# A change to a kernel

A Trainium2 kernel in Tile for eight cores. Each change is traced through the code before it is run; then its result is given, and at the end why.

## The inputs

From the reference program:

~~~python
D_MODEL = 1024
BATCH = 1
SEQ = 1024
DEPTH = 1
CTX_LEN = 256
GRID_W = 64
ATTN_HEADS = 4
ATTN_HEAD_DIM = 64
ATTN_V_DIM = 2 * ATTN_HEAD_DIM
ATTN_QK_W = ATTN_HEADS * 2 * ATTN_HEAD_DIM
ATTN_V_W = ATTN_HEADS * ATTN_V_DIM
CONV_W = 512
CONV_K = 3
MIX_W = ATTN_V_W + CONV_W
PROJ_W = 2 * ATTN_QK_W + ATTN_V_W + 3 * CONV_W
Q_BLOCK = 128
ROPE_BASE = 10000.0
ROT_AXIS = ATTN_HEAD_DIM // 2
N_EXPERTS = 16
CAP_FACTOR = 2
D_EXPERT = 1024
EPS = 1e-6
kernel_name = "hybrid_diffattn_shortconv_ecmoe_dit"
_drawn_inputs = setup_float32
def setup_float32(seed: int = 0) -> dict:
    key = jax.random.key(0)
    ks = jax.random.split(key, 24)
    f32 = jnp.float32
    nrm = lambda k, shape, s: jax.random.normal(k, shape, f32) * s
    gain = lambda k: 1.0 + 0.05 * jax.random.normal(k, (DEPTH, D_MODEL), f32)
    return {
        "x": nrm(ks[0], (BATCH, SEQ, D_MODEL), 1.0),
        "c": nrm(ks[1], (BATCH, D_MODEL), 1.0),
        "ctx": nrm(ks[2], (BATCH, CTX_LEN, D_MODEL), 1.0),
        "c_ctx": nrm(ks[3], (D_MODEL,), 1.0),
        "w_ada": nrm(ks[4], (DEPTH, D_MODEL, 6 * D_MODEL), 0.5 * D_MODEL ** -0.5),
        "b_ada": nrm(ks[5], (DEPTH, 6 * D_MODEL), 0.01),
        "norm_pre_mix": gain(ks[6]),
        "norm_post_mix": gain(ks[7]),
        "norm_pre_ffn": gain(ks[8]),
        "norm_post_ffn": gain(ks[9]),
        "w_in": nrm(ks[10], (DEPTH, D_MODEL, PROJ_W), D_MODEL ** -0.5),
        "conv_w": nrm(ks[11], (DEPTH, CONV_K, CONV_W), CONV_K ** -0.5),
        "lambda_q1": nrm(ks[12], (DEPTH, ATTN_HEAD_DIM), 0.1),
        "lambda_k1": nrm(ks[13], (DEPTH, ATTN_HEAD_DIM), 0.1),
        "lambda_q2": nrm(ks[14], (DEPTH, ATTN_HEAD_DIM), 0.1),
        "lambda_k2": nrm(ks[15], (DEPTH, ATTN_HEAD_DIM), 0.1),
        "subln_g": 1.0 + 0.05 * jax.random.normal(ks[16], (DEPTH, ATTN_V_DIM), f32),
        "w_out": nrm(ks[17], (DEPTH, MIX_W, D_MODEL), MIX_W ** -0.5),
        "w_router": nrm(ks[18], (DEPTH, D_MODEL, N_EXPERTS), D_MODEL ** -0.5),
        "w_gate": nrm(ks[19], (DEPTH, N_EXPERTS, D_MODEL, D_EXPERT), D_MODEL ** -0.5),
        "w_up": nrm(ks[20], (DEPTH, N_EXPERTS, D_MODEL, D_EXPERT), D_MODEL ** -0.5),
        "w_down": nrm(ks[21], (DEPTH, N_EXPERTS, D_EXPERT, D_MODEL), D_EXPERT ** -0.5),
    }
def setup_float32(seed=0):
    import zlib
    import numpy as np
    out = dict(_drawn_inputs(seed))
    spreads = {}
    factors = {'norm_post_ffn': 3.813,
     'lambda_q1': 2.726,
     'lambda_q2': 8.0,
     'lambda_k2': 3.059,
     'subln_g': 3.413}
    for name, (base, spread) in spreads.items():
        noise = np.random.default_rng([zlib.crc32(name.encode()), seed]).standard_normal(out[name].shape)
        drawn = base * np.exp(spread * noise) if base else spread * noise
        out[name] = __import__('jax').numpy.asarray(drawn.astype(out[name].dtype))
    for name, factor in factors.items():
        out[name] = (out[name] * factor).astype(out[name].dtype)
    return out
def setup_inputs():
    return {k: jnp.asarray(v).astype(jnp.bfloat16) for k, v in setup_float32(0).items()}
~~~

## The kernel

This version passes the check below. Parts that the changes do not touch are left out, as marked.

~~~python
import math
import numpy as np
from concourse import mybir, bass
dt = mybir.dt
AX = mybir.AxisListType.X
ALU = mybir.AluOpType
AF = mybir.ActivationFunctionType
BF, FH, F32 = dt.bfloat16, dt.float16, dt.float32
M8 = ("core_a", "core_b", "hbm")
M4 = ("core_a", "core_b")
EPS = 1e-6
def input_shard_spec():
    return {
# ... lines 14 to 17 left out
        "b_ada": (None, M8),
        "conv_w": (None, None, M4),
    }
def _consts():
    p = np.arange(128)
    ident = np.eye(128)
    R = np.zeros((128, 128))
    for m in range(128):
        b = m % 64
        blk = b // 16
        src, sg = (m + 16, -1.0) if blk in (0, 2) else (m - 16, 1.0)
        R[src, m] = sg
    tri = (p[:, None] < p[None, :]).astype(np.float64)
    ones = np.ones((128, 128))
    iota = np.tile(np.arange(128) - 1000.0, (128, 1))
    mask = np.zeros((128, 4))
# ... lines 34 to 40 stand in the diff
    inv = 10000.0 ** (-np.arange(0, 32, 2) / 32.0)
    ar = row[:, None] * inv[None]
    ac = col[:, None] * inv[None]
    ang = np.concatenate([ar, ar, ac, ac], -1)
    cs = np.stack([np.cos(ang), np.sin(ang)], 0).transpose(0, 2, 1)
    cs = np.concatenate([cs, cs], 1).transpose(1, 0, 2)
    E = np.zeros((48, 16, 128))
# ... lines 48 to 50 left out
    return (c16, np.ascontiguousarray(cs).astype(np.float16), E.reshape(48, 2048).astype(np.float16),
            ident.astype(np.float32))
def kernel(tc, ins, outs):
    nc = tc.nc
    out = outs[0]
    G = [list(range(8))]
    V, S, P, T, D = nc.vector, nc.scalar, nc.gpsimd, nc.tensor, nc.sync
    c16_np, cs_np, e48_np, idf_np = _consts()
    c16_d = nc.inline_tensor(c16_np, name="cst16")
# ... lines 60 to 65 stand in the diff
    with tc.sbuf_pool(name="sb", bufs=1) as sb, tc.sbuf_pool(name="wk", bufs=2) as wk, \
            tc.psum_pool(name="pa", bufs=2) as pa, tc.psum_pool(name="pb", bufs=2) as pb, \
            tc.psum_pool(name="pc", bufs=2) as pc:
        def A(name):
            return pa.tile([128, 1024], F32, name=name, tag="a")
        def B(name):
            return pb.tile([128, 512], F32, name=name, tag="b")
        def C(name):
# ... lines 74 to 188 stand in the diff
                T.transpose(ptb[:, k, :], xn[:, i, k * 128:(k + 1) * 128], identb[:])
            dst = xT[:, :, 1 + i * 128:1 + (i + 1) * 128] if i < 8 else xcT[:, :, (i - 8) * 128:(i - 7) * 128]
            if i % 2 == 0:
# ... lines 192 to 349 stand in the diff
                        T.matmul(ps[:, 0:n1 - n0], lhsT=qf[r0:r0 + 64, qt * 128:(qt + 1) * 128], rhs=kT[r0:r0 + 64, n0:n1],
                                 start=True, stop=True)
                        V.reduce_max(mx3[:, m * 2 + ql, pi:pi + 1], ps[:, 0:n1 - n0], axis=AX)
            for m in range(2):
                V.reduce_max(mxp[:, m * 64 + 2 * qh:m * 64 + 2 * qh + 2], mx3[:, 2 * m:2 * m + 2, :], axis=AX)
            pmt = B("pmt")
            pmtb = pmt[:].bitcast(BF)[:, 0:128]
            T.transpose(pmtb, mxp[:], identb[:])
# ... lines 358 to 364 stand in the diff
                    kt = kp * 2 + k2
                    for m in range(2):
                        r0 = m * 64
                        T.matmul(st[:, m * 512 + k2 * 256:m * 512 + (k2 + 1) * 256], lhsT=kT[r0:r0 + 64, kt * 128:(kt + 1) * 128],
                                 rhs=qf[r0:r0 + 64, qh * 256:(qh + 1) * 256], start=True, stop=False)
                    for m in range(2):
                        r0 = m * 64
# ... lines 372 to 405 stand in the diff
            cc.wait_inc(cc.sems[0], inc, acquire=[rec[:]])
        gcol = sb.tile([128, 2, 8], F32, name="gcol")
        V.tensor_tensor(gcol[:, 0, :], mv[:, 16:24, 0], cols[:, 39:47], op=ALU.mult)
        V.tensor_tensor(gcol[:, 1, :], mv[:, 40:48, 0], cols[:, 47:55], op=ALU.mult)
        G12 = sb.tile([128, 2, 1024], FH, name="G12")
        for g in range(2):
            dg = sb.tile([128, 8, 128], FH, name="dg", tag=("ds1", "ds2")[g])
            for k in range(8):
                V.tensor_scalar(dg[:, k], ident, gcol[:, g, k:k + 1], None, op0=ALU.mult)
            pgx = A("pgx")
            for hf in range(2):
                T.matmul(pgx[:, hf * 512:(hf + 1) * 512], lhsT=ones, rhs=dg[:, hf * 4:(hf + 1) * 4].rearrange("p a b -> p (a b)"),
                         start=True, stop=True)
            S.copy(G12[:, g], pgx[:])
        s2 = sb.tile([128, 8], F32, name="s2v")
        V.scalar_tensor_tensor(s2[:], mv[:, 32:40, 0], 1.0, cols[:, 30:38], op0=ALU.add, op1=ALU.mult)
        sh2 = sb.tile([128, 8], F32, name="sh2v")
        V.tensor_copy(sh2[:], mv[:, 24:32, 0])
        wrs = sb.tile([128, 8, 16], F32, name="wrs")
        V.tensor_tensor(wrs[:], wr[:], s2[:].unsqueeze(2).broadcast_to([128, 8, 16]), op=ALU.mult)
        wrf = sb.tile([128, 8, 16], F32, name="wrf")
        V.tensor_copy(wrf[:], wr[:])
        sh2b = sb.tile([128, 8, 128], F32, name="sh2b", tag="t4y")
        V.tensor_copy(sh2b[:], sh2[:].unsqueeze(2).broadcast_to([128, 8, 128]))
        pbe = B("pbe")
        for k in range(8):
            T.matmul(pbe[:, 0:16], lhsT=sh2b[:, k], rhs=wrf[:, k], start=k == 0, stop=k == 7)
        be = sb.tile([128, 16], F32, name="be")
        V.tensor_copy(be[:], pbe[:, 0:16])
        pmx = A("pmx")
        for hf in range(2):
            for j in range(8):
                a_, hh = divmod(j, 4)
                T.matmul(pmx[:, hf * 512:(hf + 1) * 512], lhsT=rec[:, a_, 2 * hh:2 * hh + 2, :].rearrange("p r t -> p (r t)"),
                         rhs=wo[:, j, hf * 512:(hf + 1) * 512], start=j == 0, stop=j == 7)
        sm = sb.tile([128, 1], F32, name="sm")
        S.activation(junk[:], pmx[:], AF.Square, accum_out=sm[:])
        rm = sb.tile([128, 1], F32, name="rm")
        rms_rstd(rm[:], sm[:], 1024)
        ht = sb.tile([128, 1024], F32, name="ht", tag="t4y")
        hh_ = sb.tile([128, 1024], F32, name="hh", tag="t4h")
        V.scalar_tensor_tensor(ht[:], pmx[:], rm[:], G12[:, 0], op0=ALU.mult, op1=ALU.mult)
        V.tensor_tensor(hh_[:], ht[:], xown[:], op=ALU.add)
        hb = sb.tile([128, 1024], BF, name="hb", tag="kt")
        V.tensor_copy(hb[:], hh_[:])
        hall = sb.tile([128, 8, 1024], BF, name="hall", tag="s1")
        with tc.collective(replica_groups=G, shared_outs=[hall[:]], sems=1) as cc:
            inc = cc.remote_dma_broadcast_einops(hall[:], hb[:], remote_sem=cc.sems[0], repeat="R p f -> S p R f")
            cc.wait_inc(cc.sems[0], inc, acquire=[hall[:]])
        sh_ = sb.tile([128, 1], F32, name="ssh")
# ... lines 456 to 464 stand in the diff
        hT = sb.tile([128, 8, 128], F32, name="hT", tag="t4y")
        S.copy(hT[:].rearrange("p a b -> p (a b)"), pht[:])
        pl = B("pl")
        for k in range(8):
            T.matmul(pl[:, 0:16], lhsT=hT[:, k], rhs=wrs[:, k], start=k == 0, stop=k == 7)
        lg = sb.tile([128, 16], F32, name="lg")
        V.scalar_tensor_tensor(lg[:], pl[:, 0:16], pay2[:, 16:17], be[:], op0=ALU.mult, op1=ALU.add)
        nm = sb.tile([128, 1], F32, name="nm")
        V.tensor_reduce(nm[:], lg[:], axis=AX, op=ALU.max, negate=True)
        ex = sb.tile([128, 16], F32, name="ex")
        es = sb.tile([128, 1], F32, name="es")
        S.activation(ex[:], lg[:], AF.Exp, bias=nm[:], accum_out=es[:])
        V.reciprocal(es[:], es[:])
        V.tensor_scalar(pay2[:, 0:16], ex[:], es[:], None, op0=ALU.mult)
        b3 = sb.tile([128, 3, 16], BF, name="b3")
        r1 = sb.tile([128, 16], F32, name="r1")
        r2 = sb.tile([128, 16], F32, name="r2")
        V.tensor_copy(b3[:, 0], pay2[:, 0:16])
        V.tensor_tensor(r1[:], pay2[:, 0:16], b3[:, 0], op=ALU.subtract)
        V.tensor_copy(b3[:, 1], r1[:])
        V.tensor_tensor(r2[:], r1[:], b3[:, 1], op=ALU.subtract)
        V.tensor_copy(b3[:, 2], r2[:])
        pt3 = B("pt3")
        pt3b = pt3[:].bitcast(BF)[0:48, 0:128]
        T.transpose(pt3b, b3[:].rearrange("p a b -> p (a b)"), identb[:])
        V.tensor_copy(pay2[0:48, 20:84].bitcast(BF), pt3b)
        affr = sb.tile([128, 8, 84], F32, name="affr", tag="snd")
        with tc.collective(replica_groups=G, shared_outs=[affr[:]], sems=1) as cc:
            inc = cc.remote_dma_broadcast_einops(affr[:], pay2[:], remote_sem=cc.sems[0], repeat="R p f -> S p R f")
            cc.wait_inc(cc.sems[0], inc, acquire=[affr[:]])
        a2 = sb.tile([128, 2, 8], F32, name="a2")
        V.tensor_copy(a2[:], affr[:, :, bass.ds(pid * 2, 2)].rearrange("p r e -> p e r"))
# ... lines 497 to 500 left out
        affT = sb.tile([48, 8, 128], BF, name="affT")
        V.tensor_copy(affT[:], affr[0:48, :, 20:84].bitcast(BF))
        sel = sb.tile([128, 2, 8], FH, name="sel")
        NB = 4
        arow2 = sb.tile([128, 2, 1024], F32, name="arow2", tag="s6")
        for e in range(2):
            par_ = A("parow")
# ... lines 508 to 515 left out
            cmp_ = sb.tile([128, 8, NB * 128], BF, name="cmp", tag="cmp")
# ... lines 517 to 532 left out
        T.matmul(ppv, lhsT=tri, rhs=sel[:], start=True, stop=False)
        T.matmul(ppv, lhsT=ones, rhs=inc_[:, :, 0:8], start=False, stop=True)
# ... lines 535 to 546 left out
        for k in range(8):
# ... lines 548 to 551 left out
            V.tensor_scalar(xsT[:, k], pxs[:, 0:256], s2[:, k:k + 1], sh2[:, k:k + 1], op0=ALU.mult, op1=ALU.add)
        yo = sb.tile([128, 2, 2, 1024], BF, name="yo", tag="s6")
        yb, OT = yo[:, 0], yo[:, 1]
        for e in range(2):
            hTe = sb.tile([128, 8, 128], BF, name="hTe", tag=f"hte{e}")
            for fq in range(2):
                pgt = B("pgt")
                put = C("put")
# ... lines 560 to 567 left out
                sl_ = sb.tile([128, 512], F32, name="sl", tag=("sl0", "sl1")[fq])
                S.activation(sl_[:], pgt[:], AF.Silu)
                V.tensor_tensor(hTe[:, fq * 4:(fq + 1) * 4].rearrange("p a b -> p (a b)"), sl_[:], put[:], op=ALU.mult)
            py = A("py")
            for hf in range(2):
                for f in range(8):
                    T.matmul(py[:, hf * 512:(hf + 1) * 512], lhsT=hTe[:, f], rhs=wd[e][:, f, hf * 512:(hf + 1) * 512],
                             start=f == 0, stop=f == 7)
            S.copy(yb[:, e, 0:512], py[:, 0:512])
            V.tensor_copy(yb[:, e, 512:1024], py[:, 512:1024])
            po_ = B("poT")
            pob = po_[:].bitcast(BF)
            for i in range(8):
                T.transpose(pob[:, i * 128:(i + 1) * 128], OHg[:, e, i], identb[:])
            V.tensor_copy(OT[:, e], pob)
        snd2 = sb.tile([128, 8, 1024], BF, name="snd2", tag="s1")
        for i in range(8):
            pf = A("pf")
            for hf in range(2):
                for e in range(2):
                    T.matmul(pf[:, hf * 512:(hf + 1) * 512], lhsT=OT[:, e, i * 128:(i + 1) * 128],
                             rhs=yb[:, e, hf * 512:(hf + 1) * 512], start=e == 0, stop=e == 1)
            S.copy(snd2[:, i, 0:512], pf[:, 0:512])
            V.tensor_copy(snd2[:, i, 512:1024], pf[:, 512:1024])
        ff = sb.tile([128, 1024], BF, name="ff", tag="ds1")
# ... lines 593 to 598 stand in the diff
        rms_rstd(rf[:], sf[:], 1024)
        ht2 = sb.tile([128, 1024], F32, name="ht2", tag="t4y")
        V.scalar_tensor_tensor(ht2[:], ff[:], rf[:], G12[:, 1], op0=ALU.mult, op1=ALU.mult)
        ob = sb.tile([128, 1024], BF, name="ob", tag="ds2")
        V.tensor_tensor(ob[:], ht2[:], hh_[:], op=ALU.add)
        oall = sb.tile([128, 8, 1024], BF, name="oall", tag="s7")
        with tc.collective(replica_groups=G, shared_outs=[oall[:]], sems=1) as cc:
            inc = cc.remote_dma_broadcast_einops(oall[:], ob[:], remote_sem=cc.sems[0], repeat="R p f -> S p R f")
            cc.wait_inc(cc.sems[0], inc, acquire=[oall[:]])
        D.dma_start(out=out[0].rearrange("(r p) f -> p r f", p=128), in_=oall[:])
~~~

## The check

Each version is built for the chip and then run in the instruction-level simulator with its race detector on. The run must end, and the outputs must be finite and agree with the reference within bounds. A version can fail by a data race, a semaphore race, a deadlock, NaN or inf, wrong values, a read of memory that it has not written, or a refusal by the build. The simulator fills memory that was never written with NaN and refuses most reads of bytes that still belong to an earlier tile. Tile gives a tile its slot at its first write; tiles of one tag take their slots in the order in which the code first writes them, while other ready work may be reordered; a deadlock over slots is found when the kernel is built.

## Change 1, to the kernel above

~~~diff
--- before.py
+++ after.py
@@ -34,7 +34,7 @@
     for q in range(128):
         if q % 64 < 4:
             mask[q, q % 64] = 1.0
-    c16 = np.concatenate([ident, R, tri, ones, iota, mask, np.zeros((128, 4))], 1).astype(np.float16)
+    c16 = np.concatenate([ident, R, tri, ones, iota, mask, np.tile(np.array([0.0, 1.0, 1.0, 0.0]), (128, 1))], 1).astype(np.float16)
     rows = 16
     row = np.repeat(np.arange(rows), 64).astype(np.float64)
     col = np.tile(np.arange(64), rows).astype(np.float64)
@@ -60,6 +60,9 @@
     cs_d = nc.inline_tensor(cs_np, name="cstrope")
     e48_d = nc.inline_tensor(e48_np, name="cste48")
     idf_d = nc.inline_tensor(idf_np, name="cstidf")
+    def after(late, early):
+        tc.add_manual_dep(late.ins, early.ins.name, mybir.DependencyInfo(mybir.DependencyClass.Sync, mybir.DependencyReason.DATA),
+                          reason="issue order")
     pid = nc.partition_id()
     h = pid // 2
     par = pid % 2
@@ -74,115 +77,115 @@
             return pc.tile([128, 512], F32, name=name, tag="c")
         vec = sb.tile([64, 128], BF, name="vec")
         V.memset(vec[:], 0.0)
-        D.dma_start(out=vec[0:8, :], in_=ins["c"][0, :].rearrange("(k p) -> k p", p=128))
-        D.dma_start(out=vec[8:16, :], in_=ins["c_ctx"][:].rearrange("(k p) -> k p", p=128))
-        D.dma_start(out=vec[16:22, :], in_=ins["b_ada"][0, :].rearrange("(k p) -> k p", p=128))
-        D.dma_start(out=vec[22:30, :], in_=ins["norm_pre_mix"][0, :].rearrange("(k p) -> k p", p=128))
-        c16 = sb.tile([128, 648], FH, name="c16")
-        D.dma_start(out=c16[:], in_=c16_d[:, :])
         s2t = sb.tile([128, 8192], BF, name="s2t", tag="s2")
         wada = s2t[:, 0:6144].rearrange("p (k n) -> p k n", k=8)
         xcT = s2t[:, 6144:8192].rearrange("p (k n) -> p k n", k=8)
+        c16 = sb.tile([128, 648], FH, name="c16")
+        S.dma_start(out=vec[0:8, :], in_=ins["c"][0, :].rearrange("(k p) -> k p", p=128))
+        S.dma_start(out=vec[8:16, :], in_=ins["c_ctx"][:].rearrange("(k p) -> k p", p=128))
+        D.dma_start(out=c16[:, 0:128], in_=c16_d[:, 0:128])
         wsrc = ins["w_ada"][0].rearrange("(k p) n -> p k n", p=128)
-        D.dma_start(out=wada[:, 0:4], in_=wsrc[:, 0:4])
-        D.dma_start(out=wada[:, 4:8], in_=wsrc[:, 4:8])
+        for k in range(0, 8, 2):
+            D.dma_start(out=wada[:, k:k + 2], in_=wsrc[:, k:k + 2])
         xown = sb.tile([128, 1024], BF, name="xown")
         D.dma_start(out=xown[:], in_=ins["x"][0, bass.ds(pid * 128, 128), :])
+        S.dma_start(out=vec[16:22, :], in_=ins["b_ada"][0, :].rearrange("(k p) -> k p", p=128))
+        S.dma_start(out=vec[22:30, :], in_=ins["norm_pre_mix"][0, :].rearrange("(k p) -> k p", p=128))
         S.dma_start(out=vec[30:38, :], in_=ins["norm_pre_ffn"][0, :].rearrange("(k p) -> k p", p=128))
         S.dma_start(out=vec[38:39, :], in_=ins["subln_g"][:, :])
         S.dma_start(out=vec[39:47, :], in_=ins["norm_post_mix"][0, :].rearrange("(k p) -> k p", p=128))
         S.dma_start(out=vec[47:55, :], in_=ins["norm_post_ffn"][0, :].rearrange("(k p) -> k p", p=128))
         S.dma_start(out=vec[55:58, :], in_=ins["conv_w"][0, :, :])
+        lam4 = sb.tile([128, 4, 64], BF, name="lam4")
         xn = sb.tile([128, 10, 1024], BF, name="xn", tag="s1")
-        for i in range(0, 8, 2):
-            D.dma_start(out=xn[:, i:i + 2], in_=ins["x"][0, i * 128:(i + 2) * 128, :].rearrange("(i p) d -> p i d", p=128))
-        D.dma_start(out=xn[:, 8:10], in_=ins["ctx"][0].rearrange("(i p) d -> p i d", p=128))
         wraw = sb.tile([128, 8, 6, 128], BF, name="wraw", tag="s3")
         wi = ins["w_in"][0].rearrange("(k p) (s n) -> p k s n", p=128, n=512)
-        for s in (1, 0, 2, 3, 4, 5):
-            D.dma_start(out=wraw[:, :, s, :], in_=wi[:, :, s, bass.ds(h * 128, 128)])
-        cs = sb.tile([128, 2, 1024], FH, name="cs", tag="cmp")
-        S.dma_start(out=cs[:], in_=cs_d[:, :, :])
-        cso = sb.tile([128, 2, 8, 64], FH, name="cso", tag="sl0")
-        cs_v = cs_d[:, :, :].rearrange("p a (c t) -> p a c t", t=128)
-        for a_ in range(2):
-            D.dma_start(out=cso[:, a_], in_=cs_v[:, a_, :, bass.ds(par * 64, 64)])
+        def load_x(i):
+            return D.dma_start(out=xn[:, i:i + 2], in_=ins["x"][0, i * 128:(i + 2) * 128, :].rearrange("(i p) d -> p i d", p=128))
+        def load_w(s):
+            return D.dma_start(out=wraw[:, :, s, :], in_=wi[:, :, s, bass.ds(h * 128, 128)])
+        load_x(0)
+        load_x(2)
+        gated = [load_x(4), load_x(6)]
+        load_w(1)
+        D.dma_start(out=c16[:, 128:648], in_=c16_d[:, 128:648])
+        load_w(0)
+        D.dma_start(out=xn[:, 8:10], in_=ins["ctx"][0].rearrange("(i p) d -> p i d", p=128))
+        cs = sb.tile([128, 2, 1088], FH, name="cs", tag="cmp")
+        D.dma_start(out=cs[:, :, 0:1024], in_=cs_d[:, :, :])
+        for s in (2, 4, 5, 3):
+            load_w(s)
+        for j, nme in enumerate(("lambda_q1", "lambda_k1", "lambda_q2", "lambda_k2")):
+            D.dma_start(out=lam4[:, j, :], in_=ins[nme][0:1, :].broadcast_to([128, 64]))
         e48 = sb.tile([48, 256], FH, name="e48")
         D.dma_start(out=e48[:], in_=e48_d[:, bass.ds(pid * 256, 256)])
         idf = sb.tile([128, 128], F32, name="idf")
         D.dma_start(out=idf[:], in_=idf_d[:, :])
-        lam4 = sb.tile([128, 4, 64], BF, name="lam4")
-        for j, nme in enumerate(("lambda_q1", "lambda_k1", "lambda_q2", "lambda_k2")):
-            S.dma_start(out=lam4[:, j, :], in_=ins[nme][0:1, :].broadcast_to([128, 64]))
         wr = sb.tile([128, 8, 16], BF, name="wr")
-        S.dma_start(out=wr[:], in_=ins["w_router"][0].rearrange("(k p) e -> p k e", p=128))
+        D.dma_start(out=wr[:], in_=ins["w_router"][0].rearrange("(k p) e -> p k e", p=128))
         wo = sb.tile([128, 8, 1024], BF, name="wo", tag="s7")
-        D.dma_start(out=wo[:], in_=ins["w_out"][0].rearrange("(k p) n -> p k n", p=128))
+        for k in range(0, 8, 2):
+            D.dma_start(out=wo[:, k:k + 2], in_=ins["w_out"][0].rearrange("(k p) n -> p k n", p=128)[:, k:k + 2])
         wg, wu, wd = [], [], []
         def load_experts():
             for e in range(2):
                 for lst, nm, tags in ((wg, "w_gate", (None, "s3")), (wu, "w_up", (None, "s4")), (wd, "w_down", ("s2", "s5"))):
                     w_ = sb.tile([128, 8, 1024], BF, name=f"{nm}{e}", tag=tags[e] or f"{nm}{e}")
                     lst.append(w_)
-                    for kk in range(0, 8, 4):
-                        D.dma_start(out=w_[:, kk:kk + 4], in_=ins[nm][0, e, kk * 128:(kk + 4) * 128, :].rearrange("(k p) f -> p k f", p=128))
+                    for kk in range(0, 8, 2):
+                        i_ = D.dma_start(out=w_[:, kk:kk + 2], in_=ins[nm][0, e, kk * 128:(kk + 2) * 128, :].rearrange("(k p) f -> p k f", p=128))
+                        if len(chunks) >= 2:
+                            after(i_, chunks[-2])
+                        chunks.append(i_)
+        chunks = []
         ident, Rm, tri, ones, iota, mask = (c16[:, 0:128], c16[:, 128:256], c16[:, 256:384], c16[:, 384:512],
                                             c16[:, 512:640], c16[:, 640:644])
         identb = sb.tile([128, 128], BF, name="identb")
         V.tensor_copy(identb[:], ident)
-        negh = sb.tile([128, 1], F32, name="negh")
-        V.memset(negh[:], -0.5)
-        posh = sb.tile([128, 16], F32, name="posh")
-        V.memset(posh[:], 0.5)
-        neghw = sb.tile([128, 16], F32, name="neghw")
-        V.memset(neghw[:], -0.5)
+        epst = sb.tile([128, 1], F32, name="epst")
+        V.memset(epst[:], EPS)
         negones = sb.tile([128, 128], BF, name="negones")
-        V.memset(negones[:], -1.0)
+        P.memset(negones[:], -1.0)
         onesb = sb.tile([128, 1], BF, name="onesb")
-        V.memset(onesb[:], 1.0)
-        def rms_rstd(dst, ssq, n):
-            m = wk.tile([128, 1], F32, name="ms", tag="ms")
-            V.tensor_scalar(m[:], ssq, 1.0 / n, EPS, op0=ALU.mult, op1=ALU.add)
-            P.tensor_tensor(dst, m[:], negh[:], op=ALU.pow)
+        P.memset(onesb[:], 1.0)
+        def rms_rstd(dst, ssq, n, w=1):
+            m = sb.tile([128, w], F32, name=f"ms{nc_[0]}")
+            nc_[0] += 1
+            S.activation(m[:], ssq, AF.Ln, bias=epst[:], scale=1.0 / n)
+            S.activation(dst, m[:], AF.Exp, scale=-0.5)
+        nc_ = [0]
         pv = B("pv")
-        pvb = pv[:].bitcast(BF)[:, 0:64]
-        T.transpose(pvb, vec[:], identb[0:64, 0:64])
+        pvb = pv[:].bitcast(BF)[:, 0:16]
+        T.transpose(pvb, vec[0:16, :], identb[0:16, 0:16])
+        csil = sb.tile([128, 2, 8], FH, name="csil")
+        S.activation(csil[:].rearrange("p a b -> p (a b)"), pvb, AF.Silu)
+        S.preload_act_table_set("natural_log_exp_and_others")
+        pv2 = B("pv2")
+        pv2b = pv2[:].bitcast(BF)[:, 0:64]
+        T.transpose(pv2b, vec[:], identb[0:64, 0:64])
         cols = sb.tile([128, 64], F32, name="cols")
-        V.tensor_copy(cols[:], pvb)
-        csil = sb.tile([128, 2, 8], FH, name="csil")
-        S.activation(csil[:].rearrange("p a b -> p (a b)"), cols[:, 0:16], AF.Silu)
+        V.tensor_copy(cols[:], pv2b)
         pm = B("pm")
-        for j in range(6):
-            for k in range(8):
-                T.matmul(pm[:, 2 * j:2 * j + 2], lhsT=wada[:, k, j * 128:(j + 1) * 128], rhs=csil[:, :, k],
-                         start=k == 0, stop=k == 7)
+        for k in range(8):
+            for j in range(6):
+                last_pm = T.matmul(pm[:, 2 * j:2 * j + 2], lhsT=wada[:, k, j * 128:(j + 1) * 128], rhs=csil[:, :, k],
+                                   start=k == 0 and j == 0, stop=k == 7, skip_group_check=True)
+        for g_ in gated:
+            after(g_, last_pm)
         pay = sb.tile([128, 14], F32, name="pay")
         V.memset(pay[:, 13:14], 0.0)
+        junk = sb.tile([128, 1024], BF, name="junk")
+        S.activation(junk[:], xown[:], AF.Square, accum_out=pay[:, 12:13])
         V.tensor_tensor(pay[:, 0:12].rearrange("p (j v) -> p j v", v=2), pm[:, 0:12].rearrange("p (j v) -> p j v", v=2),
                         cols[:, 16:22].unsqueeze(2).broadcast_to([128, 6, 2]), op=ALU.add)
-        junk = sb.tile([128, 1024], BF, name="junk")
-        S.activation(junk[:], xown[:], AF.Square, accum_out=pay[:, 12:13])
         modr = sb.tile([128, 8, 14], F32, name="modr")
         with tc.collective(replica_groups=G, shared_outs=[modr[:]], sems=1) as cc:
             inc = cc.remote_dma_broadcast_einops(modr[:], pay[:], remote_sem=cc.sems[0], repeat="R p f -> S p R f")
             cc.wait_inc(cc.sems[0], inc, acquire=[modr[:]])
-        mod = sb.tile([128, 8, 12], F32, name="mod")
-        V.tensor_copy(mod[:], modr[:, :, 0:12])
-        mv = mod[:].rearrange("p r (j v) -> p (r j) v", v=2)
-        ss = sb.tile([128, 10], F32, name="ss")
-        V.tensor_copy(ss[:, 0:8], modr[:, :, 12])
-        for i in range(2):
-            S.activation(junk[:], xn[:, 8 + i], AF.Square, accum_out=ss[:, 8 + i:9 + i])
-        msx = sb.tile([128, 10], F32, name="msx")
-        V.tensor_scalar(msx[:], ss[:], 1.0 / 1024, EPS, op0=ALU.mult, op1=ALU.add)
-        std = sb.tile([128, 10], F32, name="std")
-        rstd = sb.tile([128, 10], F32, name="rstd")
-        P.tensor_tensor(std[:], msx[:], posh[:, 0:10], op=ALU.pow)
-        P.tensor_tensor(rstd[:], msx[:], neghw[:, 0:10], op=ALU.pow)
-        xT = sb.tile([128, 8, 1028], BF, name="xT", tag="s4")
-        V.memset(xT[:, :, 0:1], 0.0)
-        V.memset(xT[:, :, 1025:1028], 0.0)
-        for i in range(10):
+        xT = sb.tile([128, 8, 1092], BF, name="xT", tag="s4")
+        P.memset(xT[:, :, 0:1], 0.0)
+        P.memset(xT[:, :, 1025:1092], 0.0)
+        def xpose(i):
             pt = B(f"xt{i}") if i % 2 == 0 else C(f"xt{i}")
             ptb = pt[:].bitcast(BF).rearrange("p (k t) -> p k t", k=8)
             for k in range(8):
@@ -192,158 +195,121 @@
                 V.tensor_copy(dst, ptb)
             else:
                 S.copy(dst, ptb)
-        xo = sb.tile([128, 8, 8, 66], BF, name="xo", tag="s6")
-        for k in range(8):
-            src = xT[:, k, bass.ds(par * 64, 960 + 2)]
-            P.tensor_copy(xo[:, k, 0:7], src[:, 0:896].rearrange("p (c t) -> p c t", t=128)[:, :, 0:66])
-            P.tensor_copy(xo[:, k, 7], src[:, 896:962])
-        s1 = sb.tile([128, 8, 2], F32, name="s1")
+        for i in range(4):
+            xpose(i)
+        mod = sb.tile([128, 8, 12], F32, name="mod")
+        V.tensor_copy(mod[:], modr[:, :, 0:12])
+        mv = mod[:].rearrange("p r (j v) -> p (r j) v", v=2)
+        ss = sb.tile([128, 10], F32, name="ss")
+        rstd = sb.tile([128, 10], F32, name="rstd")
+        rms_rstd(rstd[:, 0:8], modr[:, :, 12], 1024, 8)
+        s1 = sb.tile([128, 8, 2], F32, name="s1v")
         V.scalar_tensor_tensor(s1[:], mv[:, 8:16, :], 1.0, cols[:, 22:30].unsqueeze(2).broadcast_to([128, 8, 2]),
                                op0=ALU.add, op1=ALU.mult)
         shv = sb.tile([128, 8, 2], FH, name="shv")
         V.tensor_copy(shv[:], mv[:, 0:8, :])
         s5t = sb.tile([128, 8192], FH, name="s5t", tag="s5")
-        wp = s5t[:, 0:6144].rearrange("p (k s n) -> p k s n", k=8, s=6)
-        wc = s5t[:, 6144:8192].rearrange("p (k s n) -> p k s n", k=8, s=2)
-        pbx = A("pbx")
-        pbc = B("pbc")
-        wr2 = wraw[:].rearrange("p k s n -> p k (s n)")
-        for lo, hi in ((0, 512), (512, 768)):
+        wp = s5t[:, 0:6144].rearrange("p (s k n) -> p s k n", k=8, s=6)
+        wc = s5t[:, 6144:8192].rearrange("p (s k n) -> p s k n", k=8, s=2)
+        wr2 = wraw[:].rearrange("p k s n -> p s k n")
+        def scale_w(s, v=0):
+            dst = wp[:, s] if v == 0 else wc[:, s - 1]
+            V.tensor_tensor(dst, wr2[:, s], s1[:, :, v:v + 1].broadcast_to([128, 8, 128]), op=ALU.mult)
+        def scale_w1(s, v=0):
             for k in range(8):
-                T.matmul(pbx[0:1, lo:hi], lhsT=shv[:, k, 0:1], rhs=wr2[:, k, lo:hi], start=k == 0, stop=k == 7)
-        for k in range(8):
-            T.matmul(pbc[0:1, 0:256], lhsT=shv[:, k, 1:2], rhs=wr2[:, k, 128:384], start=k == 0, stop=k == 7)
-        for k in range(8):
-            V.tensor_scalar(wp[:, k, 0:3].rearrange("p s n -> p (s n)"), wr2[:, k, 0:384], s1[:, k, 0:1], None, op0=ALU.mult)
-            V.tensor_scalar(wc[:, k].rearrange("p s n -> p (s n)"), wr2[:, k, 128:384], s1[:, k, 1:2], None, op0=ALU.mult)
-        for k in range(8):
-            V.tensor_scalar(wp[:, k, 3:6].rearrange("p s n -> p (s n)"), wr2[:, k, 384:768], s1[:, k, 0:1], None, op0=ALU.mult)
-        brow = sb.tile([1, 768], FH, name="brow")
-        S.copy(brow[:], pbx[0:1, 0:768])
-        bcrow = sb.tile([1, 256], FH, name="bcrow")
-        S.copy(bcrow[:], pbc[0:1, 0:256])
-        dstd = sb.tile([128, 10, 128], FH, name="dstd", tag="ds1")
+                dst = wp[:, s, k] if v == 0 else wc[:, s - 1, k]
+                V.tensor_scalar(dst, wr2[:, s, k], s1[:, k, v:v + 1], None, op0=ALU.mult)
+        scale_w1(1)
         drstd = sb.tile([128, 10, 128], FH, name="drstd", tag="ds2")
-        for i in range(10):
-            V.tensor_scalar(dstd[:, i], ident, std[:, i:i + 1], None, op0=ALU.mult)
+        for i in range(8):
             V.tensor_scalar(drstd[:, i], ident, rstd[:, i:i + 1], None, op0=ALU.mult)
-        stdr = sb.tile([1, 1284], FH, name="stdr", tag="hte1")
-        rsb = sb.tile([128, 1284], FH, name="rsb", tag="hte0")
-        for t_ in (stdr, rsb):
-            V.memset(t_[:, 0:1], 0.0)
-            V.memset(t_[:, 1025:1028], 0.0)
-        for dsrc, dst, np_ in ((dstd, stdr, 1), (drstd, rsb, 128)):
-            px = A("px")
-            for hf in range(2):
-                T.matmul(px[0:np_, hf * 512:(hf + 1) * 512], lhsT=ones[:, 0:np_],
-                         rhs=dsrc[:, hf * 4:(hf + 1) * 4].rearrange("p i t -> p (i t)"), start=True, stop=True)
-            pxc = B("pxc")
-            T.matmul(pxc[0:np_, 0:256], lhsT=ones[:, 0:np_], rhs=dsrc[:, 8:10].rearrange("p i t -> p (i t)"), start=True, stop=True)
-            S.copy(dst[0:np_, 1:1025], px[0:np_, 0:1024])
-            S.copy(dst[0:np_, 1028:1284], pxc[0:np_, 0:256])
-        stdo = sb.tile([1, 8, 66], FH, name="stdo")
-        rso = sb.tile([128, 8, 66], FH, name="rso")
-        for srct, dstt in ((stdr, stdo), (rsb, rso)):
-            src = srct[:, bass.ds(par * 64, 962)]
-            V.tensor_copy(dstt[:, 0:7], src[:, 0:896].rearrange("p (c t) -> p c t", t=128)[:, :, 0:66])
-            V.tensor_copy(dstt[:, 7], src[:, 896:962])
+        rsb = sb.tile([128, 1348], FH, name="rsb", tag="hte0")
+        P.memset(rsb[:, 0:1], 0.0)
+        P.memset(rsb[:, 1025:1092], 0.0)
+        px = A("px")
+        for hf in range(2):
+            T.matmul(px[:, hf * 512:(hf + 1) * 512], lhsT=ones,
+                     rhs=drstd[:, hf * 4:(hf + 1) * 4].rearrange("p i t -> p (i t)"), start=True, stop=True)
+        S.copy(rsb[:, 1:1025], px[:])
+        csr = sb.tile([128, 2, 1088], FH, name="csr", tag="csr")
+        for a_ in range(2):
+            V.tensor_tensor(csr[:, a_, 0:1024], cs[:, a_, 0:1024], rsb[:, 1:1025], op=ALU.mult)
+        P.memset(csr[:, :, 1024:1088], 0.0)
+        P.memset(cs[:, :, 1024:1088], 0.0)
+        for i in range(4, 8):
+            xpose(i)
+        scale_w1(0)
+        pbias = B("pbias")
+        bias = sb.tile([128, 12], F32, name="bias")
+        def bias_cols(secs):
+            for s in secs:
+                for k in range(8):
+                    T.matmul(pbias[:, 2 * s:2 * s + 2], lhsT=wr2[:, s, k], rhs=shv[:, k, :],
+                             start=s == secs[0] and k == 0, stop=k == 7, skip_group_check=True)
+            lo, hi = 2 * min(secs), 2 * max(secs) + 2
+            V.tensor_copy(bias[:, lo:hi], pbias[:, lo:hi])
+        bias_cols((0, 1))
+        btk = sb.tile([128, 2, 1024], FH, name="btk", tag="t4h")
+        btq = sb.tile([128, 2, 8, 64], FH, name="btq", tag="sl0")
+        def view(t_, off, w):
+            return t_[:, bass.ds(off, 1024)].rearrange("p (c t) -> p c t", t=128)[:, :, 0:w]
+        P0 = par * 64
+        for a_ in range(2):
+            V.tensor_scalar(btk[:, a_], cs[:, a_, 0:1024], bias[:, 2:3], None, op0=ALU.mult)
+            V.tensor_scalar(btq[:, a_], view(cs[:, a_], P0, 64), bias[:, 0:1], None, op0=ALU.mult)
         kT = sb.tile([128, 1280], FH, name="kT", tag="kt")
-        qT = sb.tile([128, 8, 64], FH, name="qT")
-        kk_ = sb.tile([128, 2, 1024], FH, name="kk", tag="t4y")
-        k16, tk = kk_[:, 0], kk_[:, 1]
-        q16 = sb.tile([128, 8, 64], FH, name="q16")
+        qT = sb.tile([128, 512], FH, name="qT")
+        ab = sb.tile([128, 2, 1024], FH, name="ab", tag="t4y")
+        abq = sb.tile([128, 2, 8, 64], FH, name="abq")
         for hf in range(2):
             pk = B("pk")
-            sl = slice(1 + hf * 512, 1 + (hf + 1) * 512)
             for k in range(8):
-                T.matmul(pk[:], lhsT=wp[:, k, 1], rhs=xT[:, k, sl], start=k == 0, stop=False)
-            T.matmul(pk[:], lhsT=brow[:, 128:256], rhs=stdr[:, sl], start=False, stop=True)
-            V.tensor_tensor(k16[:, hf * 512:(hf + 1) * 512], pk[:], rsb[:, sl], op=ALU.mult)
-        pkc = B("pkc")
-        for k in range(8):
-            T.matmul(pkc[:, 0:256], lhsT=wc[:, k, 0], rhs=xcT[:, k, :], start=k == 0, stop=False)
-        T.matmul(pkc[:, 0:256], lhsT=bcrow[:, 0:128], rhs=stdr[:, 1028:1284], start=False, stop=True)
-        V.tensor_tensor(kT[:, 1024:1280], pkc[:, 0:256], rsb[:, 1028:1284], op=ALU.mult)
+                T.matmul(pk[:], lhsT=wp[:, 1, k], rhs=xT[:, k, 1 + hf * 512:1 + (hf + 1) * 512], start=k == 0, stop=k == 7)
+            sl = slice(hf * 512, (hf + 1) * 512)
+            for a_ in range(2):
+                V.tensor_tensor(ab[:, a_, sl], pk[:], csr[:, a_, sl], op=ALU.mult)
         pq = C("pq")
         pq3 = pq[:].rearrange("p (c t) -> p c t", t=64)
         for k in range(8):
-            T.matmul(pq3, lhsT=wp[:, k, 0], rhs=xo[:, k, :, 1:65], start=k == 0, stop=False)
-        T.matmul(pq3, lhsT=brow[:, 0:128], rhs=stdo[:, :, 1:65], start=False, stop=True)
-        V.tensor_tensor(q16[:], pq3, rso[:, :, 1:65], op=ALU.mult)
+            T.matmul(pq3, lhsT=wp[:, 0, k], rhs=view(xT[:, k], P0 + 1, 64), start=k == 0, stop=k == 7)
+        for a_ in range(2):
+            V.tensor_tensor(abq[:, a_], pq3, view(csr[:, a_], P0, 64), op=ALU.mult)
         for hf in range(2):
             pr = C("pr")
             sl = slice(hf * 512, (hf + 1) * 512)
-            T.matmul(pr[:], lhsT=Rm, rhs=k16[:, sl], start=True, stop=True)
-            V.tensor_tensor(tk[:, sl], k16[:, sl], cs[:, 0, sl], op=ALU.mult)
-            t2 = wk.tile([128, 512], FH, name="t2", tag="t2")
-            V.tensor_tensor(t2[:], pr[:], cs[:, 1, sl], op=ALU.mult)
-            V.tensor_tensor(kT[:, sl], tk[:, sl], t2[:], op=ALU.add)
+            for n_, (l_, r_) in enumerate(((ident, btk[:, 0, sl]), (Rm, btk[:, 1, sl]), (ident, ab[:, 0, sl]), (Rm, ab[:, 1, sl]))):
+                T.matmul(pr[:], lhsT=l_, rhs=r_, start=n_ == 0, stop=n_ == 3)
+            S.copy(kT[:, sl], pr[:])
         prq = C("prq")
-        T.matmul(prq[:], lhsT=Rm, rhs=q16[:].rearrange("p c t -> p (c t)"), start=True, stop=True)
-        tq = wk.tile([128, 8, 64], FH, name="tq", tag="t2")
-        V.tensor_tensor(tq[:], q16[:], cso[:, 0], op=ALU.mult)
-        t2q = wk.tile([128, 8, 64], FH, name="t2q", tag="t2")
-        V.tensor_tensor(t2q[:], prq[:].rearrange("p (c t) -> p c t", t=64), cso[:, 1], op=ALU.mult)
-        V.tensor_tensor(qT[:], tq[:], t2q[:], op=ALU.add)
-        qf = qT[:].rearrange("p c t -> p (c t)")
-        vv = sb.tile([128, 10, 130], FH, name="vv", tag="sl1")
-        V.memset(vv[:, :, 128:130], 1.0)
-        for i in range(10):
-            pvv = C("pvv")
-            for k in range(8):
-                if i < 8:
-                    T.matmul(pvv[:, 0:128], lhsT=xT[:, k, 1 + i * 128:1 + (i + 1) * 128], rhs=wp[:, k, 2], start=k == 0, stop=False)
-                else:
-                    T.matmul(pvv[:, 0:128], lhsT=xcT[:, k, (i - 8) * 128:(i - 7) * 128], rhs=wc[:, k, 1], start=k == 0, stop=False)
-            if i < 8:
-                T.matmul(pvv[:, 0:128], lhsT=stdr[:, 1 + i * 128:1 + (i + 1) * 128], rhs=brow[:, 256:384], start=False, stop=True)
-            else:
-                T.matmul(pvv[:, 0:128], lhsT=stdr[:, 1028 + (i - 8) * 128:1028 + (i - 7) * 128], rhs=bcrow[:, 128:256], start=False, stop=True)
-            S.activation(vv[:, i, 0:128], pvv[:, 0:128], AF.Copy, scale=rstd[:, i:i + 1])
-        snd = sb.tile([128, 8, 2, 64], FH, name="snd", tag="snd")
-        gx = sb.tile([128, 4, 8, 66], FH, name="gx", tag="t4h")
-        gcn, xcn, gbn, uu = gx[:, 0], gx[:, 1], gx[:, 2, :, 0:64], gx[:, 3]
-        for s, dstt in ((4, gcn), (5, xcn)):
-            for hf in range(2):
-                pg = C("pg")
-                pg3 = pg[:, 0:264].rearrange("p (c t) -> p c t", t=66)
-                for k in range(8):
-                    T.matmul(pg3, lhsT=wp[:, k, s], rhs=xo[:, k, hf * 4:(hf + 1) * 4, :], start=k == 0, stop=False)
-                T.matmul(pg3, lhsT=brow[:, s * 128:(s + 1) * 128], rhs=stdo[:, hf * 4:(hf + 1) * 4, :], start=False, stop=True)
-                V.tensor_tensor(dstt[:, hf * 4:(hf + 1) * 4, :], pg3, rso[:, hf * 4:(hf + 1) * 4, :], op=ALU.mult)
-        pgb = C("pgb")
-        pgb3 = pgb[:].rearrange("p (c t) -> p c t", t=64)
-        for k in range(8):
-            T.matmul(pgb3, lhsT=wp[:, k, 3], rhs=xo[:, k, :, 1:65], start=k == 0, stop=False)
-        T.matmul(pgb3, lhsT=brow[:, 384:512], rhs=stdo[:, :, 1:65], start=False, stop=True)
-        V.tensor_tensor(gbn, pgb3, rso[:, :, 1:65], op=ALU.mult)
-        P.tensor_tensor(uu, gcn, xcn, op=ALU.mult)
-        yy = sb.tile([128, 2, 8, 64], F32, name="yy", tag="t4y")
-        y0, y1 = yy[:, 0], yy[:, 1]
-        P.tensor_scalar(y0, uu[:, :, 0:64], cols[:, 55:56], None, op0=ALU.mult)
-        V.scalar_tensor_tensor(y1, uu[:, :, 1:65], cols[:, 56:57], y0, op0=ALU.mult, op1=ALU.add)
-        V.scalar_tensor_tensor(y0, uu[:, :, 2:66], cols[:, 57:58], y1, op0=ALU.mult, op1=ALU.add)
-        P.tensor_tensor(snd[:, :, 1, :], y0, gbn, op=ALU.mult)
-        load_experts()
-        lp = sb.tile([128, 2, 64], F32, name="lp")
-        V.tensor_tensor(lp[:], lam4[:, 0::2, :], lam4[:, 1::2, :], op=ALU.mult)
-        ls = sb.tile([128, 2], F32, name="ls")
-        V.reduce_sum(ls[:], lp[:], axis=AX)
-        le = sb.tile([128, 2], F32, name="le")
-        S.activation(le[:], ls[:], AF.Exp)
-        nlam = sb.tile([128, 1], F32, name="nlam")
-        lam_init = 0.8 - 0.6 * math.exp(-0.3 * 0)
-        V.scalar_tensor_tensor(nlam[:], le[:, 1:2], -lam_init, le[:, 0:1], op0=ALU.add, op1=ALU.subtract)
-        sg = sb.tile([128, 1], F32, name="sg")
-        V.tensor_scalar(sg[:], cols[:, 38:39], 1.0 - lam_init, None, op0=ALU.mult)
+        for n_, (l_, r_) in enumerate(((ident, btq[:, 0]), (Rm, btq[:, 1]), (ident, abq[:, 0]), (Rm, abq[:, 1]))):
+            T.matmul(prq[:], lhsT=l_, rhs=r_.rearrange("p c t -> p (c t)"), start=n_ == 0, stop=n_ == 3)
+        S.copy(qT[:], prq[:])
+        qf = qT[:]
+        for i in range(2):
+            S.activation(junk[:], xn[:, 8 + i], AF.Square, accum_out=ss[:, 8 + i:9 + i])
+        rms_rstd(rstd[:, 8:10], ss[:, 8:10], 1024, 2)
+        for i in range(8, 10):
+            V.tensor_scalar(drstd[:, i], ident, rstd[:, i:i + 1], None, op0=ALU.mult)
+        pxc = C("pxc")
+        T.matmul(pxc[:, 0:256], lhsT=ones, rhs=drstd[:, 8:10].rearrange("p i t -> p (i t)"), start=True, stop=True)
+        S.copy(rsb[:, 1092:1348], pxc[:, 0:256])
+        scale_w1(1, 1)
+        for i in range(8, 10):
+            xpose(i)
+        pkc = B("pkc")
+        for k in range(8):
+            T.matmul(pkc[:, 0:256], lhsT=wc[:, 0, k], rhs=xcT[:, k, :], start=k == 0, stop=k == 7)
+        kc_ = sb.tile([128, 256], FH, name="kc")
+        V.tensor_tensor(kc_[:], pkc[:, 0:256], rsb[:, 1092:1348], op=ALU.mult)
+        V.tensor_scalar(kT[:, 1024:1280], kc_[:], bias[:, 3:4], None, op0=ALU.add)
         PT = sb.tile([128, 2, 5, 1024], FH, name="PT", tag="s1")
-        for qh in range(2):
+        def pass1(qh):
             mxp = sb.tile([128, 128], BF, name=f"mxp{qh}")
-            V.memset(mxp[:], 0.0)
+            P.memset(mxp[:], 0.0)
             mx3 = sb.tile([128, 4, 3], F32, name=f"mx3{qh}")
-            for ql in range(2):
-                qt = qh * 2 + ql
-                for pi, (n0, n1) in enumerate(((0, 512), (512, 1024), (1024, 1280))):
+            for pi, (n0, n1) in enumerate(((0, 512), (512, 1024), (1024, 1280))):
+                for ql in range(2):
+                    qt = qh * 2 + ql
                     for m in range(2):
                         ps = B("ps1")
                         r0 = m * 64
@@ -358,7 +324,10 @@
             mxr = sb.tile([128, 2, 128], BF, name=f"mxr{qh}")
             V.tensor_tensor(mxr[:], pmtb.unsqueeze(1).broadcast_to([128, 2, 128]),
                             mask[:, 2 * qh:2 * qh + 2].unsqueeze(2).broadcast_to([128, 2, 128]), op=ALU.mult)
-            mxf = mxr[:].rearrange("p a b -> p (a b)")
+            return mxr[:].rearrange("p a b -> p (a b)")
+        snd = sb.tile([128, 8, 2, 64], FH, name="snd", tag="snd")
+        def pass2(qh, mxf):
+            po = [C("po"), C("po")]
             for kp in range(5):
                 st = A("st")
                 for k2 in range(2):
@@ -372,34 +341,106 @@
                         T.matmul(st[:, m * 512 + k2 * 256:m * 512 + (k2 + 1) * 256], lhsT=negones[r0:r0 + 64, :],
                                  rhs=mxf[r0:r0 + 64, :], start=False, stop=True)
                 S.activation(PT[:, qh, kp], st[:], AF.Exp, scale=0.125)
+                for k2 in range(2):
+                    kt = kp * 2 + k2
+                    for ql in range(2):
+                        for m in range(2):
+                            off = m * 512 + k2 * 256 + ql * 128
+                            T.matmul(po[ql][:, m * 256:m * 256 + 129], lhsT=PT[:, qh, kp, off:off + 128], rhs=vv[:, kt, 0:129],
+                                     start=kt == 0 and m == 0, stop=kt == 9, skip_group_check=True)
             for ql in range(2):
                 qt = qh * 2 + ql
-                ov = []
-                for m in range(2):
-                    po = C("po")
-                    for kt in range(10):
-                        off = m * 512 + (kt % 2) * 256 + ql * 128
-                        T.matmul(po[:, 0:129], lhsT=PT[:, qh, kt // 2, off:off + 128], rhs=vv[:, kt, 0:129],
-                                 start=kt == 0, stop=kt == 9)
-                    ov.append(po)
+                p_ = po[ql]
                 rc = sb.tile([128, 2], F32, name=f"rc{qt}")
-                V.reciprocal(rc[:, 0:1], ov[0][:, 128:129])
-                V.reciprocal(rc[:, 1:2], ov[1][:, 128:129])
+                V.reciprocal(rc[:], p_[:].rearrange("p (m f) -> p m f", m=2)[:, :, 128])
                 V.tensor_scalar(rc[:, 1:2], rc[:, 1:2], nlam[:], None, op0=ALU.mult)
                 o0 = wk.tile([128, 128], F32, name="o0", tag="o0")
-                S.activation(o0[:], ov[0][:, 0:128], AF.Copy, scale=rc[:, 0:1])
+                S.activation(o0[:], p_[:, 0:128], AF.Copy, scale=rc[:, 0:1])
                 o1 = wk.tile([128, 128], F32, name="o1", tag="o1")
-                V.scalar_tensor_tensor(o1[:], ov[1][:, 0:128], rc[:, 1:2], o0[:], op0=ALU.mult, op1=ALU.add)
+                V.scalar_tensor_tensor(o1[:], p_[:, 256:384], rc[:, 1:2], o0[:], op0=ALU.mult, op1=ALU.add)
                 so = wk.tile([128, 1], F32, name="so", tag="so")
                 S.activation(junk[:, 0:128], o1[:], AF.Square, accum_out=so[:])
                 ro = wk.tile([128, 1], F32, name="ro", tag="ro")
                 rms_rstd(ro[:], so[:], 128)
                 on = wk.tile([128, 128], FH, name="on", tag="on")
                 V.tensor_scalar(on[:], o1[:], ro[:], None, op0=ALU.mult)
-                pot = C("pot")
+                pot = B("pot")
                 poth = pot[:].bitcast(FH)[:, 0:128]
                 T.transpose(poth, on[:], ident)
                 V.tensor_scalar(snd[:, 2 * qt:2 * qt + 2, 0, :], poth.rearrange("p (c t) -> p c t", t=64), sg[:], None, op0=ALU.mult)
+        mxf0 = pass1(0)
+        shb = sb.tile([128, 2, 8, 128], FH, name="shb", tag="t4y")
+        for v_ in range(2):
+            P.tensor_copy(shb[:, v_], shv[:, :, v_:v_ + 1].broadcast_to([128, 8, 128]))
+        scale_w1(2)
+        scale_w1(2, 1)
+        pbv = C("pbv")
+        for v_ in range(2):
+            for k in range(8):
+                T.matmul(pbv[:, v_ * 128:(v_ + 1) * 128], lhsT=shb[:, v_, k], rhs=wr2[:, 2, k], start=k == 0 and v_ == 0, stop=k == 7,
+                         skip_group_check=True)
+        bvb = sb.tile([128, 2, 128], FH, name="bvb")
+        S.copy(bvb[:].rearrange("p a b -> p (a b)"), pbv[:, 0:256])
+        vv = sb.tile([128, 10, 130], FH, name="vv", tag="sl1")
+        P.memset(vv[:, :, 128:130], 1.0)
+        for i in range(10):
+            pvv = C("pvv")
+            for k in range(8):
+                if i < 8:
+                    T.matmul(pvv[:, 0:128], lhsT=xT[:, k, 1 + i * 128:1 + (i + 1) * 128], rhs=wp[:, 2, k], start=k == 0, stop=k == 7)
+                else:
+                    T.matmul(pvv[:, 0:128], lhsT=xcT[:, k, (i - 8) * 128:(i - 7) * 128], rhs=wc[:, 1, k], start=k == 0, stop=k == 7)
+            S.activation(vv[:, i, 0:128], pvv[:, 0:128], AF.Copy, scale=rstd[:, i:i + 1])
+            P.tensor_tensor(vv[:, i, 0:128], vv[:, i, 0:128], bvb[:, 0 if i < 8 else 1], op=ALU.add)
+        lp = sb.tile([128, 2, 64], F32, name="lp")
+        P.tensor_tensor(lp[:], lam4[:, 0::2, :], lam4[:, 1::2, :], op=ALU.mult)
+        ls = sb.tile([128, 2], F32, name="ls")
+        V.reduce_sum(ls[:], lp[:], axis=AX)
+        le = sb.tile([128, 2], F32, name="le")
+        S.activation(le[:], ls[:], AF.Exp)
+        nlam = sb.tile([128, 1], F32, name="nlam")
+        lam_init = 0.8 - 0.6 * math.exp(-0.3 * 0)
+        V.scalar_tensor_tensor(nlam[:], le[:, 1:2], -lam_init, le[:, 0:1], op0=ALU.add, op1=ALU.subtract)
+        sg = sb.tile([128, 1], F32, name="sg")
+        V.tensor_scalar(sg[:], cols[:, 38:39], 1.0 - lam_init, None, op0=ALU.mult)
+        mxf1 = pass1(1)
+        pass2(0, mxf0)
+        for s in (4, 5, 3):
+            scale_w1(s)
+        pbias = B("pbias2")
+        bias_cols((3, 4, 5))
+        gx = sb.tile([128, 4, 8, 66], FH, name="gx", tag="t4h")
+        gcn, xcn, gbn, uu = gx[:, 0], gx[:, 1], gx[:, 2, :, 0:64], gx[:, 3]
+        for s, dstt in ((4, gcn), (5, xcn)):
+            pg = A("pg")
+            for hf in range(2):
+                pg3 = pg[:, hf * 512:hf * 512 + 264].rearrange("p (c t) -> p c t", t=66)
+                for k in range(8):
+                    if hf == 0:
+                        rhs = view(xT[:, k], P0, 66)[:, 0:4, :]
+                    else:
+                        rhs = view(xT[:, k], P0, 66)[:, 4:8, :]
+                    T.matmul(pg3, lhsT=wp[:, s, k], rhs=rhs, start=k == 0, stop=k == 7)
+            pgv = pg[:].rearrange("p (h x) -> p h x", h=2)[:, :, 0:264].rearrange("p h (c t) -> p h c t", t=66)
+            V.tensor_tensor(dstt.rearrange("p (h c) t -> p h c t", h=2), pgv,
+                            view(rsb, P0, 66).rearrange("p (h c) t -> p h c t", h=2), op=ALU.mult)
+        pgb = C("pgb")
+        pgb3 = pgb[:].rearrange("p (c t) -> p c t", t=64)
+        for k in range(8):
+            T.matmul(pgb3, lhsT=wp[:, 3, k], rhs=view(xT[:, k], P0 + 1, 64), start=k == 0, stop=k == 7)
+        V.tensor_tensor(gbn, pgb3, view(rsb, P0 + 1, 64), op=ALU.mult)
+        P.tensor_scalar(xcn, xcn, bias[:, 10:11], None, op0=ALU.add)
+        V.scalar_tensor_tensor(uu, gcn, bias[:, 8:9], xcn, op0=ALU.add, op1=ALU.mult)
+        P.tensor_tensor(uu[:, 0, 0:1], uu[:, 0, 0:1], c16[:, bass.ds(644 + par * 2, 1)], op=ALU.mult)
+        P.tensor_tensor(uu[:, 7, 65:66], uu[:, 7, 65:66], c16[:, bass.ds(645 + par * 2, 1)], op=ALU.mult)
+        yy = sb.tile([128, 2, 8, 64], F32, name="yy", tag="t4y")
+        y0, y1 = yy[:, 0], yy[:, 1]
+        V.tensor_scalar(y0, uu[:, :, 0:64], cols[:, 55:56], None, op0=ALU.mult)
+        V.scalar_tensor_tensor(y1, uu[:, :, 1:65], cols[:, 56:57], y0, op0=ALU.mult, op1=ALU.add)
+        V.scalar_tensor_tensor(y0, uu[:, :, 2:66], cols[:, 57:58], y1, op0=ALU.mult, op1=ALU.add)
+        V.scalar_tensor_tensor(snd[:, :, 1, :], gbn, bias[:, 6:7], y0, op0=ALU.add, op1=ALU.mult)
+        load_experts()
+        pass2(1, mxf1)
         rec = sb.tile([128, 2, 8, 64], FH, name="rec", tag="sl0")
         with tc.collective(replica_groups=G, shared_outs=[rec[:]], sems=1) as cc:
             inc = cc.remote_dma_broadcast_einops(rec[:], snd[:], remote_sem=cc.sems[0], rearrange="R p S a f -> S p a R f")
@@ -456,9 +497,7 @@
         S.activation(junk[:], hh_[:], AF.Square, accum_out=sh_[:])
         pay2 = sb.tile([128, 84], F32, name="pay2")
         V.memset(pay2[:], 0.0)
-        m2 = sb.tile([128, 1], F32, name="m2")
-        V.tensor_scalar(m2[:], sh_[:], 1.0 / 1024, EPS, op0=ALU.mult, op1=ALU.add)
-        P.tensor_tensor(pay2[:, 16:17], m2[:], negh[:], op=ALU.pow)
+        rms_rstd(pay2[:, 16:17], sh_[:], 1024)
         pht = A("pht")
         for k in range(8):
             T.transpose(pht[:, k * 128:(k + 1) * 128], hh_[:, k * 128:(k + 1) * 128], idf[:])
@@ -593,6 +632,7 @@
         with tc.collective(replica_groups=G, shared_outs=[ff[:]], shared_ins=[snd2[:]], sems=1) as cc:
             inc = cc.remote_dma_broadcast_einops(ff[:], snd2[:], remote_sem=cc.sems[0], reduce="R p S f -> S p f", op=ALU.add)
             cc.wait_inc(cc.sems[0], inc, acquire=[ff[:]], acquire_for_writing=[snd2[:]])
+        S.preload_act_table_set("natural_log_exp_and_others")
         sf = sb.tile([128, 1], F32, name="sf")
         S.activation(junk[:], ff[:], AF.Square, accum_out=sf[:])
         rf = sb.tile([128, 1], F32, name="rf")
~~~

### Trace

1. The diff in order.
   - `c16` columns 644:648 become 0,1,1,0.
   - `after` adds manual edges.
   - Loads are split and reordered on `D` and `S`; two x loads are gated; `cs` grows to 1088 columns (tag "cmp").
   - Expert loads are cut into chunks of two, each tied to the chunk two back.
   - `rms_rstd` becomes Ln then Exp.
   - `pm` runs k outside, j inside, with one start.
   - `xT` grows to 1092 columns (tag "s4"); `xo`, `stdr`, `brow`, `stdo`, `rso` go.
   - Bias becomes columns `bias` from `pbias` (tag "b"); RoPE is done by four matmuls; `csr`, `btk`, `btq`, `ab`, `abq` are new.
   - Attention splits into `pass1` and `pass2`, with both `po` tiles in tag "c".
   - v bias comes from `bvb`; the convolution gets edge masks.
   - `pay2[:, 16:17]` uses `rms_rstd`, and a table preload is added late.

2. The gated loads: can `D` deadlock? `gated` holds x tiles 4-7, made to wait for `last_pm`. Whatever is scheduled behind them on `D` also waits. `last_pm` needs `wada` (on `D`, ahead), `csil` from `vec[0:16]` (on `S`), and `identb` from `c16[:, 0:128]` (on `D`, ahead). The other `c16` half may stand behind the gate but writes columns 128:648, disjoint from the read of 0:128. `pv2` needs all of `vec`, entirely on `S`. No path returns from `last_pm` to a load behind the gate, given tracking by overlapping access.

3. `pm`: only k=0, j=0 starts. The Trainium skill's PSUM page says a start clears the bits of the whole bank in the written quadrants, and a matmul without it overwrites where the bit is clear. So j=1..5 at k=0 overwrite columns 2..11, and k=1..7 accumulate. At k=7 all twelve columns hold sums of eight. One start per bank is exactly the safe idiom, and the matmuls share one engine and one bank in code order.

4. `pbias`: for secs (0,1) the start is at s=0, k=0, and section 1 overwrites columns 2:4 first. Section 1 is loaded before section 0; could its matmuls go ahead of the start? They write the same bank from TensorE, for which queue order is kept, and `shv` comes only after the `modr` collective. For (3,4,5) the start is s=3; lo=6, hi=12, so reads match the written columns. The closure reads the reassigned `pbias`, made before the second call.

5. `rms_rstd`: `nc_` is set after the def but before any call. With w=8, `m` is [128,8] and `modr[:, :, 12]` is [128,8]. exp(-0.5·ln(ssq/n+EPS)) equals the old power. `epst` is written before. Inputs are positive or zero plus EPS, so Ln stays finite.

6. Views: `view` takes 1024 columns from a register offset. For par=1: `xT` at 65 ends at 1089 of 1092; `rsb` at 65 ends at 1089, and its zeros cover 1025:1092 before the context part at 1092:1348; `cs` and `csr` at 64 end at 1088, their last 64 zeroed. Elements used at c=7: `xT` 960..1025 at width 66, all written. Inside bounds.

7. RoPE: before, sin multiplied Rᵀk; now R acts on sin·k. R joins rows 16 apart within a pair, and `ang` repeats `ar, ar, ac, ac`, so the angle is the same on both rows and the products commute. `bias[:, 2:3]` is section 1 for x, column 0 is q, column 3 is context k, which is not rotated in either version. `kT` 0:1024 and 1024:1280 are both written before `pass1`. This matches.

8. v: `vv` = rstd·(xW) + `bvb`, index 0 for i<8, else 1. `pbv` starts once; columns 128:256 overwrite at v_=1. `P.tensor_tensor` touches SBUF only. Column 128 is set to 1. `pass2(0)` follows all writes.

9. `po`: two "c" tiles, one bank each, columns 0:129 and 256:385. Start at kt=0, m=0; m=1 overwrites; kt=9 ends. Both m need the same `PT` block. `rc` reads columns 128 and 384, both written. Could the two held slots starve another "c" tile? Nothing else in tag "c" is created inside `pass2`; `pot` moved to tag "b". `pvv` and `pbv` are released before, `pgb` comes after. No cycle.

10. Convolution edges: with bias added after, token -1 would give a nonzero product. `uu[:, 0, 0:1]` takes column 644+2·par: 0 for par 0, 1 for par 1. `uu[:, 7, 65:66]` takes 645+2·par: 1 and then 0. Exactly the outer edges become zero. Biases 8, 10, 6 belong to sections 4, 5, 3, matching `gcn`, `xcn`, `gbn`. `pg` puts each 264-column half in its own bank, and `pgv` reads only those.

11. Tag turns: "t4y" goes `ab`, `shb`, `yy`, `sh2b`; "t4h" `btk`, `gx`, `hh`; "sl0" `btq`, `rec`; "s1" `xn`, `PT`. Each earlier tile's last reader stands before the next first write. `load_experts` comes after the last uses of `wraw`, `xT`, `s5t` and `s2t`, and chunk edges point backwards only.

12. Space: `csr` adds 4352 bytes, `xT` 1024, `abq` over `q16` 1024, `kc` and `bvb` 1024. Gone are `brow` 1536, `bcrow` 512, `stdo` and `rso` 2112, `t2` slots 2048, about 0.5 KiB each in "ds1" and "hte1", and 256 in "s6". The two sides nearly cancel; the total cannot be formed from the printed lines.

13. Weighing: nothing traced leads to a failure. The riskiest new access is the no-start matmul on shared banks, closed by the single start issued first in code order on one engine; next is the gate, closed by the disjoint `c16` columns. Residual risk lies in the builder accepting the forward manual edge. The forecast is a pass.

Verdict before the run: it passes the check (chance of passing: 82 in 100).

### Result

The version passed the check.

## Why change 1 passed

A near version deadlocked:

~~~text
concourse.bass_interp.DeadlockException: Deadlock detected!
Tile s1_295 (needed by I-296, InstTensorScalarPtr from kernel.py::207) is waiting for a slot of tag 's1' (without tag= or offset=, a tile's tag is its name) of pool 'sb' (bufs=1); all of that tag's slots are held by xn_137.
Tile rec_1151 (needed by I-1152, InstRemoteDMABroadcastHostgenTriggerAnt from kernel.py::445) is waiting for a slot of tag 'sl0' of pool 'sb' (bufs=1); all of that tag's slots are held by btq_397.
Tile dg_1173 (needed by I-1174, InstTensorScalarPtr from kernel.py::455) is waiting for a slot of tag 'ds2' of pool 'sb' (bufs=1); all of that tag's slots are held by drstd_308.
[cut]
~~~

From that version to this one:

~~~diff
--- before.py
+++ after.py
@@ -204,5 +204,5 @@
         rstd = sb.tile([128, 10], F32, name="rstd")
         rms_rstd(rstd[:, 0:8], modr[:, :, 12], 1024, 8)
-        s1 = sb.tile([128, 8, 2], F32, name="s1")
+        s1 = sb.tile([128, 8, 2], F32, name="s1v")
         V.scalar_tensor_tensor(s1[:], mv[:, 8:16, :], 1.0, cols[:, 22:30].unsqueeze(2).broadcast_to([128, 8, 2]),
                                op0=ALU.add, op1=ALU.mult)
~~~

The place most easily broken is the name of the modulation scale. A tile without `tag=` or `offset=` takes its name as its tag. In the near version `s1 = sb.tile([128, 8, 2], F32, name="s1")` therefore joined tag 's1' of pool 'sb' (bufs=1), which `xn` holds through `tag="s1"`.

The message says s1_295 waits for a slot held by xn_137. `xn` cannot give it up until all its readers have run, and `xpose` for tiles 4-7 and 8-9 and the Square over `xn[:, 8 + i]` are written after the first write of `s1`. By the tag rule those later readers hold the slot. Two of them also wait on `s1`, since tiles of one tag are first written in code order: the tile of `xpose(8)` follows `pk` in tag "b" and that of `xpose(9)` follows `pq` in tag "c", and the matmuls into `pk` and `pq` read `wp`, which `scale_w1` makes from `s1` (read from the code; the message does not print this part).

The other two lines, rec_1151 behind btq_397 and dg_1173 behind drstd_308, are likely downstream: those holders' readers come after the stuck point.

In this version `name="s1v"` gives the tile its own tag, so only `PT` and later tiles follow `xn` there. The kernel before the change also had `name="s1"`, but all ten transposes and both Squares stood before that tile's first write, so `xn` could be released. Moving reads of `xn` below it is what made the rename necessary.

On a chip. No chip run of this version is shown, and a pass in the simulator leaves that open.

The trace in hindsight. The forecast was right, but the deciding risk was missed. Step 11 lists the turns of "s1" as "`xn`, `PT`" and never tests that a name is a tag; the rename to `s1v` appears in no step. Its order for `xn` and `PT` is true.

Step 13 calls "the no-start matmul on shared banks" the riskiest access; the near run shows the tag was.

Step 12 says "Gone are `brow` 1536, `bcrow` 512, `stdo` and `rso` 2112": `stdo` and `rso` are 8·66·2 = 1056 each, so 2112 holds. It counts the new `csr` rightly at 2·1088·2 = 4352 bytes, but forms no total; the build settles space.

Step 13's doubt about the "forward manual edge" is settled by the pass, as is step 2's gate.

To carry over. When a change moves reads of a tagged tile past the first write of another tile, compare that tile's default tag, its name, with the explicit tags of the same pool; a bufs=1 collision can deadlock the build.
